# A change to a kernel

A Trainium2 kernel in raw Bass. Each change is traced through the code before it is run; then its result is given, and at the end why.

## The inputs

From the reference program:

~~~python
D_MODEL = 2048
BATCH = 1
SEQ = 256
DEPTH = 1
HEAD_DIM = 128
ROPE_THETA = 10000.0
Q_BLOCK = 128
LN_EPS = 1e-5
DEEPNORM_ALPHA = (2 * DEPTH) ** 0.25
DEEPNORM_BETA = (8 * DEPTH) ** -0.25
FFN_HIDDEN = 256 * ((8 * D_MODEL // 3 + 255) // 256)
NSA_HEADS = 8
NSA_KV_GROUPS = 2
NSA_HPG = NSA_HEADS // NSA_KV_GROUPS
CMP_BLOCK = 32
CMP_STRIDE = 16
CMP_HIDDEN = 2 * HEAD_DIM
SEL_BLOCK = 64
SEL_TOPK = 16
WIN = 512
DIL_PATTERNS = ((128, 1), (512, 4), (2048, 16))
N_DIL = len(DIL_PATTERNS)
DIL_HPG = 4
DIL_HEADS = N_DIL * DIL_HPG
NSA_Q_W = NSA_HEADS * HEAD_DIM
NSA_KV_W = NSA_KV_GROUPS * HEAD_DIM
NSA_GATE_W = NSA_HEADS * 3
DIL_W = DIL_HEADS * HEAD_DIM
IN_SIZES = (NSA_Q_W, NSA_KV_W, NSA_KV_W, NSA_KV_W, NSA_KV_W, NSA_KV_W, NSA_KV_W, NSA_GATE_W,
            DIL_W, DIL_W, DIL_W, D_MODEL, D_MODEL)
IN_WIDTH = sum(IN_SIZES)
BRANCH_A_W = NSA_HEADS * HEAD_DIM
BRANCH_B_W = DIL_HPG * HEAD_DIM
kernel_name = "hybrid_nsa_dilated_macaron_deepnorm"
~~~

The reference program's inputs, by name, type and shape:

~~~text
x: float32 [1, 256, 2048]
ffn1_w_gate: float32 [1, 2048, 5632]
ffn1_w_up: float32 [1, 2048, 5632]
ffn1_w_down: float32 [1, 5632, 2048]
ln_ffn1_g: float32 [1, 2048]
ln_ffn1_b: float32 [1, 2048]
w_in: float32 [1, 2048, 11288]
cmp_k_pos: float32 [1, 32, 128]
cmp_k_w1: float32 [1, 4096, 256]
cmp_k_w2: float32 [1, 256, 128]
cmp_v_pos: float32 [1, 32, 128]
cmp_v_w1: float32 [1, 4096, 256]
cmp_v_w2: float32 [1, 256, 128]
w_branch_a: float32 [1, 1024, 2048]
w_branch_b: float32 [1, 512, 2048]
w_o: float32 [1, 2048, 2048]
ln_mix_g: float32 [1, 2048]
ln_mix_b: float32 [1, 2048]
ffn2_w_gate: float32 [1, 2048, 5632]
ffn2_w_up: float32 [1, 2048, 5632]
ffn2_w_down: float32 [1, 5632, 2048]
ln_ffn2_g: float32 [1, 2048]
ln_ffn2_b: float32 [1, 2048]
~~~

## The kernel

This version passes the check below. Parts that the changes do not touch are left out, as marked.

~~~python
from contextlib import ExitStack
import numpy as np
import concourse.bass as bass
from concourse import mybir
F32 = mybir.dt.float32
F32R = mybir.dt.float32r
ALU = mybir.AluOpType
ACT = mybir.ActivationFunctionType
AX_X = mybir.AxisListType.X
P = 128
D = 2048
TOKENS = 256
TILES = TOKENS // P
HEAD = 128
HIDDEN = 5632
COLS = 512
KT = D // P
FT = HIDDEN // P
RING = 4
SLOT_KT = 2
SLOT = SLOT_KT * COLS
LAG = 2
BANKS = 4
OUT_PIECES = ((0, 1024), (1024, 1536), (1536, D))
# ... lines 25 to 30 stand in the diff
ALPHA = 2.0 ** 0.25
EPS = 1e-5
FFN_UNIT = 4.0
UNIT = (FFN_UNIT, 1.0, FFN_UNIT)
SCALE = HEAD ** -0.5
MASKED = -1e30
GU_CHUNKS = HIDDEN // COLS
GU_SLOTS = KT // SLOT_KT
DOWN_SLOTS = FT // SLOT_KT
OUT_CHUNKS = D // COLS
GROUPS = 2
HPG = 4
NSA_HEADS = GROUPS * HPG
CMP_BLOCK, CMP_STRIDE = 32, 16
N_CMP = (TOKENS - CMP_BLOCK) // CMP_STRIDE + 1
CMP_HIDDEN = 2 * HEAD
CMP_SLOTS = CMP_BLOCK // 4
N_BLK = GROUPS * N_CMP
WIDE = 66
PATTERNS = ((128, 1), (512, 4), (2048, 16))
NSA_GATES = NSA_HEADS * 3
W_GATE0 = 2560
GELU_C = (2.0 / np.pi) ** 0.5
DIL0 = W_GATE0 + NSA_GATES
MIX_ORDER = [("kv", 1024), ("kv", 1536), ("kv", 2048), ("q", 0), ("q", 512)]
for _p in range(3):
    MIX_ORDER += [("q", DIL0 + _p * 512), ("k", DIL0 + 1536 + _p * 512), ("v", DIL0 + 3072 + _p * 512)]
MIX_ORDER += [("gate", DIL0 + 4608 + _n * 512) for _n in range(8)]
CHUNK_BUF = [0, 1, 2, 3, 4, 5, 6, 7, 8, 9, 10, 11, 12, 13, 0, 1, 2, 5, 6, 7, 3, 4]
SPREAD_FROM, SPREAD = 4, 4
MIX_SEQ = [(_o, _s) for _o in range(SPREAD_FROM) for _s in range(8)]
for _n in range(4 * SPREAD):
    MIX_SEQ += [(SPREAD_FROM + _n // 4, 2 * _n % 8), (SPREAD_FROM + _n // 4, 2 * _n % 8 + 1), (("cmp", _n // 8), _n % 8)]
MIX_SEQ += [(_o, _s) for _o in range(SPREAD_FROM + SPREAD, len(MIX_ORDER)) for _s in range(8)]
MIX_SLOTS = len(MIX_SEQ)
CHUNK_END = {_o: _n for _n, (_o, _s) in enumerate(MIX_SEQ) if _s == 7}
ENDED = {_n: _o for _o, _n in CHUNK_END.items() if _o in range(len(MIX_ORDER))}
CMP_END = [CHUNK_END[("cmp", _v)] for _v in range(2)]
CMP_BANK = BANKS - 1
SLC, WINDOW, CMP, DIL = range(4)
Z_PIECES = ((0, 512), (512, 1024), (1024, 2048))
PIECES = 2 * SPLIT + KT // SLOT_KT - SPLIT
UNITS = [(SLC, 0, 44), (WINDOW, 0, 0), (SLC, 1, 0), (WINDOW, 1, 0), (CMP, 0, 0), (CMP, 1, 0),
         (DIL, 0, 86), (DIL, 1, 106), (DIL, 2, 131)]
CLASSES = 4
def by_class(u):
    kind, g, _ = UNITS[u]
    return kind == DIL and PATTERNS[g][1] % CLASSES == 0
def n_blocks(u):
    return 2 if UNITS[u][0] == CMP or by_class(u) else 3
class Plan:
    def __init__(self):
# ... lines 83 to 87 left out
def plan():
# ... lines 89 to 94 left out
    def ffn(f):
        for j in range(GU_SLOTS):
# ... lines 97 to 103 left out
    for j in range(GU_SLOTS):
# ... lines 105 to 189 left out
def build(nc, x, w1_gate, w1_up, w1_down, ln1_g, ln1_b, w_in, ck_pos, ck_w1, ck_w2, cv_pos, cv_w1, cv_w2,
          w_a, w_b, w_o, ln2_g, ln2_b, w2_gate, w2_up, w2_down, ln3_g, ln3_b, rope_c, masks_c, small_c, out):
    (w1_gate, w1_up, w1_down, ln1_g, ln1_b, w_in, ck_pos, ck_w1, ck_w2, cv_pos, cv_w1, cv_w2, w_a, w_b, w_o,
     ln2_g, ln2_b, w2_gate, w2_up, w2_down, ln3_g, ln3_b) = (
        a[0] for a in (w1_gate, w1_up, w1_down, ln1_g, ln1_b, w_in, ck_pos, ck_w1, ck_w2, cv_pos, cv_w1, cv_w2,
# ... lines 195 to 198 left out
    with ctx:
        def sb(name, shape, dt=F32, stack=ctx):
            return stack.enter_context(nc.sbuf_tensor(name, shape, dt))
        def sem(name):
            return ctx.enter_context(nc.semaphore(name))
# ... lines 204 to 213 left out
        raw = sb("raw", [P, RING, SLOT])
        w_hi = sb("w_hi", [P, RING, SLOT], F32R)
        w_lo = sb("w_lo", [P, RING, SLOT], F32R)
# ... lines 217 to 233 left out
        gate_t = sb("gate_t", [P, TILES, COLS], F32, over)
        hid = sb("hid", [P, TILES, COLS], F32, over)
        over.close()
        chunks_lo = sb("chunks_lo", [P, 8, TILES, COLS])
# ... lines 238 to 246 left out
        chunks_hi = sb("chunks_hi", [P, 6, TILES, COLS])
        rot_q = sb("rot_q", [P, TILES, COLS])
        rot_k = sb("rot_k", [P, TILES, COLS])
        rot_tmp = sb("rot_tmp", [P, TILES, COLS])
# ... lines 251 to 285 left out
        by_token = [nc.dram_tensor(f"by_token{v}", [TOKENS, COLS], F32, kind="Internal").ap() for v in range(3)]
# ... lines 287 to 291 left out
        raw_loaded = [sem(f"raw_loaded{r}") for r in range(RING)]
        hi_done = sem("hi_done")
        lo_done = sem("lo_done")
        slots_used = sem("slots_used")
        acc_emptied = [sem("acc_emptied0"), sem("acc_emptied1")]
        bank_filled = sem("bank_filled")
        bank_emptied = [sem(f"bank_emptied{b}") for b in range(BANKS)]
        hi_moved = sem("hi_moved")
        x_loaded = [sem(f"x_loaded{q}") for q in range(len(X_PARTS))]
        small_loaded = sem("small_loaded")
        consts_loaded = sem("consts_loaded")
        mix_consts_loaded = sem("mix_consts_loaded")
        cw2_loaded = sem("cw2_loaded")
        ln_nat_loaded = sem("ln_nat_loaded")
        resid_ready = sem("resid_ready")
        gate_tanh = sem("gate_tanh")
        var_ready = sem("var_ready")
        var_biased = sem("var_biased")
        std_ready = sem("std_ready")
        norm_ready = sem("norm_ready")
        first_half_affine = sem("first_half_affine")
        z_dve = sem("z_dve")
        z_act = sem("z_act")
        lo_pairs = sem("lo_pairs")
        stats_done = sem("stats_done")
        roped = sem("roped")
        blk_ready = sem("blk_ready")
        blk_rounded = sem("blk_rounded")
        blk_split = sem("blk_split")
        gelu_in = sem("gelu_in")
        gelu_tanh = sem("gelu_tanh")
        gelu_out = sem("gelu_out")
        folds_ready = sem("folds_ready")
        pads_zeroed = sem("pads_zeroed")
        wg_rounded = sem("wg_rounded")
        wg_split = sem("wg_split")
        max_ready = sem("max_ready")
        probs_ready = sem("probs_ready")
        o_ready = sem("o_ready")
        dil_shift = sem("dil_shift")
        v_saved = [sem("v_saved0"), sem("v_saved1")]
        v_by_class = [sem("v_by_class0"), sem("v_by_class1")]
        o_saved = sem("o_saved")
        o_by_class = sem("o_by_class")
        dil_exp = sem("dil_exp")
        ob_ready = sem("ob_ready")
        merged = sem("merged")
        dve_step = sem("dve_step")
        pool_step = sem("pool_step")
        out_ready = sem("out_ready")
        stored = sem("stored")
# ... lines 343 to 349 stand in the diff
        down_slot = [GU_CHUNKS * 2 * GU_SLOTS, 0]
        mix_slot = down_slot[0] + OUT_CHUNKS * DOWN_SLOTS
        tail_slot = mix_slot + MIX_SLOTS
        TAIL_SLOTS = OUT_CHUNKS * 6 + OUT_CHUNKS * GU_SLOTS
        gu_slot[1] = tail_slot + TAIL_SLOTS
        down_slot[1] = gu_slot[1] + GU_CHUNKS * 2 * GU_SLOTS
        ahead = [0, SPLIT]
        gu_acc = [0, 0]
        down_acc = [2 * GU_CHUNKS, 0]
        mix_acc = down_acc[0] + OUT_CHUNKS
        ab_acc = mix_acc + len(MIX_ORDER)
        o_acc = ab_acc + 2 * OUT_CHUNKS
        gu_acc[1] = o_acc + OUT_CHUNKS
        down_acc[1] = gu_acc[1] + 2 * GU_CHUNKS
        assert all(v % 4 == 0 for v in (*gu_slot, *down_slot, mix_slot, tail_slot))
        assert all(v % 2 == 0 for v in (*gu_acc, *down_acc, mix_acc, ab_acc, o_acc))
        def ring_turn(n0, i, per, s):
            return i * (per // RING) + (n0 + s) // RING + 1
        def load_slot(sp, src, n0, i, per, s):
            if not (isinstance(i, int) and n0 + i * per + s < RING):
                sp.wait_ge(lo_done, i * per + (n0 + s - RING + 1))
            r = (n0 + s) % RING
            dst = raw[:, r, :].rearrange("p (t n) -> p t n", n=src.shape[2])
            sp.dma_start(dst, src).then_inc(raw_loaded[r], 16)
        spare = {mix_slot: (act_hi, act_lo, KT // 2), gu_slot[1]: (oT_hi, oT_lo, 0)}
        LAST_SPARE = OUT_CHUNKS * DOWN_SLOTS - RING
        def weights(n0, s):
            if n0 in spare and s < SPARE:
                t, kt = spare[n0][s], spare[n0][2]
                return [t[:, kt + 4 * v:kt + 4 * v + 4, :].rearrange("p k n -> p (k n)") for v in range(2)]
            if n0 == down_slot[1] and s >= LAST_SPARE:
                e = s - LAST_SPARE
                t, kt = (act_hi, act_lo)[e // 2], e % 2 * (KT // 2)
                return [t[:, kt + 4 * v:kt + 4 * v + 4, :].rearrange("p k n -> p (k n)") for v in range(2)]
            r = (n0 + s - (SPARE if mix_slot <= n0 < gu_slot[1] else 2 * SPARE if n0 >= gu_slot[1] else 0)) % RING
            return w_hi[:, r, :], w_lo[:, r, :]
        def round_slot(act, n0, i, per, s):
            r = (n0 + s) % RING
            act.wait_ge(raw_loaded[r], ring_turn(n0, i, per, s) * 16)
            if n0 in spare and isinstance(i, int) and i == 0 and s < SPARE:
                act.wait_ge(slots_used, down_slot[0] if n0 == mix_slot else tail_slot + 6 * OUT_CHUNKS)
            elif n0 == down_slot[1] and s >= LAST_SPARE:
                act.wait_ge(slots_used, down_slot[1])
            elif n0 in spare and isinstance(i, int) and i == 0 and s < SPARE + RING:
                act.wait_ge(slots_used, n0 + s - RING + 1 - SPARE)
            elif not (isinstance(i, int) and n0 + i * per + s < RING):
                act.wait_ge(slots_used, i * per + (n0 + s - RING + 1))
            nc.scalar.activation(weights(n0, s if isinstance(i, int) and i == 0 else s + per)[0], raw[:, r, :],
                                 ACT.Copy).then_inc(hi_done, 1)
        def split_slot(dve, n0, i, per, s):
            r = (n0 + s) % RING
            hi, lo = weights(n0, s if isinstance(i, int) and i == 0 else s + per)
            dve.wait_ge(hi_done, i * per + (n0 + s + 1))
            nc.vector.tensor_tensor(lo, raw[:, r, :], hi.bitcast(F32), ALU.subtract).then_inc(lo_done, 1)
        def multiply_slot(pe, a_hi, a_lo, kt0, pair, first, last, n0, i, per, s, tiles=range(TILES)):
            b_hi, b_lo = weights(n0, s if isinstance(i, int) and i == 0 else s + per)
            outs = [(k, tile) for k in range(SLOT_KT) for tile in tiles]
            pe.wait_ge(hi_done, i * per + (n0 + s + 1))
            for k, tile in outs:
                o, at = acc[:, 2 * pair + tile, :], slice(tile * P, (tile + 1) * P)
                hi = b_hi[:, k * COLS:(k + 1) * COLS]
# ... lines 411 to 413 left out
            for k, tile in outs:
                o, at = acc[:, 2 * pair + tile, :], slice(tile * P, (tile + 1) * P)
                lo = b_lo[:, k * COLS:(k + 1) * COLS]
# ... lines 417 to 461 left out
        def round_pair(act, name, dst, scale=1.0):
            t = T[name]
            wait_filled(act, t)
            if name[0] == "oT" and name[1] >= 4:
                for d, v in zip(in_token_order(name, dst), by_class_in_bank(name)):
                    ins = nc.scalar.activation(d, v, ACT.Copy)
                ins.then_inc(hi_moved, 1)
                return
            nc.scalar.activation(dst, bank[:, t.bank, :], ACT.Copy, scale=scale).then_inc(hi_moved, 1)
# ... lines 471 to 488 left out
        w_gu = [(w1_gate, w1_up), (w2_gate, w2_up)]
        w_dn = [w1_down, w2_down]
        def rows(w):
            return w.rearrange("(t p) n -> p t n", p=P)
        def bank_use(name, i):
            return i + T[name].use
        mix_src = []
        for order, s in MIX_SEQ:
            if order not in range(len(MIX_ORDER)):
                w = (ck_w1, cv_w1)[order[1]]
                mix_src.append(rows(w)[:, 4 * s:4 * s + 4, :])
            else:
                col = MIX_ORDER[order][1]
                mix_src.append(rows(w_in)[:, 2 * s:2 * s + 2, col:col + COLS])
        for n in range(OUT_CHUNKS):
            for w, ns in ((w_a, 4), (w_b, 2)):
                mix_src += [rows(w)[:, 2 * s:2 * s + 2, n * COLS:(n + 1) * COLS] for s in range(ns)]
        for n in range(OUT_CHUNKS):
            mix_src += [rows(w_o)[:, 2 * s:2 * s + 2, n * COLS:(n + 1) * COLS] for s in range(8)]
        assert len(mix_src) == MIX_SLOTS + TAIL_SLOTS
        merge_at = {6 * n + 5 + 3: n for n in range(OUT_CHUNKS)}
        def gate_chunk(act, order):
            wait_acc_full(act, mix_slot + CHUNK_END[order] + 1)
            b = CHUNK_BUF[order]
            last = ("pv", 3, 1) if b < 3 else ("pv", 6, 1) if b >= 5 else ("qT", 5, 1)
            wait_filled(act, T[last])
            nc.scalar.activation(chunk_buf(order), acc_pair(mix_acc + order), ACT.Tanh, scale=0.5) \
                .then_inc(acc_emptied[(mix_acc + order) % 2], 1)
        def move_heads(act, name, t):
            u = name[1]
            wait_filled(act, t)
            src = bank[:, t.bank, :].rearrange("p (h n) -> p h n", n=P)
            dst = qT if name[0] == "qT" else kT
            if by_class(u):
                src = src.rearrange("p h (a r) -> p h a r", r=CLASSES)
                dst = dst.rearrange("p h (r t a) -> p t h a r", r=CLASSES, t=TILES)[:, name[2]]
            else:
                dst = dst[:, :, name[2] * P:(name[2] + 1) * P]
            nc.scalar.activation(dst, src, ACT.Copy).then_inc(bank_emptied[t.bank], 1)
        n_exps = [1 if kind == CMP else 2 * HPG for kind, _, _ in UNITS]
        exps_before = [sum(n_exps[:u]) for u in range(len(UNITS) + 1)]
        def exponentials(act, u, heads):
            kind = UNITS[u][0]
            if kind == CMP and heads.start:
                return
            act.wait_ge(max_ready, u + 1)
            if kind == CMP:
                v = s0[:, 0, 0:8 * N_CMP]
                nc.scalar.activation(v, v, ACT.Exp, scale=SCALE).then_inc(probs_ready, 1)
                return
            for e in heads:
                v = s0[:, e] if e < HPG else s1[:, e - HPG, 0:P] if by_class(u) else s1[:, e - HPG]
                nc.scalar.activation(v, v, ACT.Exp, bias=negmax[:, u, e:e + 1], scale=SCALE,
                                     accum_out=sums[:, u, e:e + 1]).then_inc(probs_ready, 1)
        block = ctx.enter_context(nc.Block())
        @block.sync
        def _(sp):
            def load_x(q):
# ... lines 547 to 556 stand in the diff
            def gu_chunk(f, i):
                for h in range(2):
# ... lines 559 to 566 stand in the diff
                            for q in ((1,), (2,), (), (3, 4))[s] if s < 4 else ():
                                load_x(q)
                            if s == 4:
                                load_vectors()
            def load_vectors():
                for v, a in enumerate((ln1_g, ln1_b, ln2_g, ln2_b)):
                    sp.dma_start(vec_rows[16 * v:16 * v + 16, :], a.rearrange("(t p) -> t p", p=P)) \
                        .then_inc(consts_loaded, 16)
                sp.dma_start(pos_rows[:, 0, :], ck_pos).then_inc(consts_loaded, 16)
                sp.dma_start(pos_rows[:, 1, :], cv_pos).then_inc(consts_loaded, 16)
            def ffn(f):
                gu_chunk(f, 0)
                if f == 0:
                    load_ln(0)
                with sp.Fori(1, GU_CHUNKS) as i:
                    gu_chunk(f, i)
                if f == 1:
                    sp.wait_ge(resid_ready, 2)
                    load_ln(2)
                with sp.Fori(0, 2) as i:
                    for c in range(2):
                        for s in range(DOWN_SLOTS):
                            src = rows(w_dn[f])[:, 2 * s:2 * s + 2, bass.ds(i * (2 * COLS) + c * COLS, COLS)]
                            load_slot(sp, src, down_slot[f], i, 2 * DOWN_SLOTS, c * DOWN_SLOTS + s)
            def load_ln(which):
                g, b = ((ln1_g, ln1_b), (ln2_g, ln2_b), (ln3_g, ln3_b))[which]
                for v, a in enumerate((g, b)):
                    sp.dma_start(ln_nat[:, v, :], a.rearrange("(a n) -> a n", a=1).broadcast_to([P, D])) \
                        .then_inc(ln_nat_loaded, 16)
            ffn(0)
            for pos in range(MIX_SLOTS + TAIL_SLOTS):
                load_slot(sp, mix_src[pos], mix_slot, 0, 0, pos)
                if pos == 4:
                    sp.wait_ge(slots_used, mix_slot)
                    sp.dma_start(rope[:, :, :, :], rope_c).then_inc(mix_consts_loaded, 16)
                    sp.dma_start(masks[:, :, :], masks_c).then_inc(mix_consts_loaded, 16)
                    sp.dma_start(small[:, 0:n_small], small_c[:, 0:n_small]).then_inc(mix_consts_loaded, 16)
                    sp.dma_start(wg_raw.rearrange("p (t n) -> p t n", n=NSA_GATES),
                                 rows(w_in)[:, :, W_GATE0:W_GATE0 + NSA_GATES]) \
                        .then_inc(mix_consts_loaded, 16)
                if pos == 32:
                    sp.wait_ge(resid_ready, 1)
                    for v, w in enumerate((ck_w2, cv_w2)):
                        sp.dma_start(cw2[:, v, :, :], w.rearrange("(t p) n -> p t n", p=P)) \
                            .then_inc(cw2_loaded, 16)
                for u in (7, 8):
                    g = UNITS[u][1]
                    c = mix_acc + 7 + 3 * g
                    if pos == CHUNK_END[7 + 3 * g] + LAG + RING + 2:
                        sp.wait_ge(acc_emptied[c % 2], c // 2 + 1)
                        sp.dma_start(by_token[g].rearrange("(t p) n -> p t n", p=P), chunk_buf(7 + 3 * g)) \
                            .then_inc(v_saved[g - 1], 16)
                    if pos == pl.at[("qT", u, 1)] + LAG + RING + 2:
                        wait_moved(sp, T[("qT", u, 1)])
                        sp.wait_ge(v_saved[g - 1], 16)
                        for r in range(2):
                            sp.dma_start(chunk_buf(5 + 3 * g)[64 * r:64 * r + 64], class_rows(by_token[g], r)) \
                                .then_inc(v_by_class[g - 1], 16)
                if pos == pl.at[("pv", 6, 1)] + LAG + RING + 1:
                    for tile in range(TILES):
                        wait_moved(sp, T[("pv", 6, tile)])
                    sp.wait_ge(probs_ready, exps_before[7])
                    sp.wait_ge(o_ready, 8)
                    sp.dma_start(by_token[0].rearrange("(t p) n -> p t n", p=P), o_dil[0]).then_inc(o_saved, 16)
                    for t, rows_ in zip(stats_by_token, (negmax, sums)):
                        sp.dma_start(t.rearrange("(t p) n -> p t n", p=P), rows_[:, 6].rearrange("p (t n) -> p t n", t=TILES)) \
                            .then_inc(o_saved, 16)
                if pos == pl.at[("pv", 6, 1)] + LAG + RING + 4:
                    sp.wait_ge(o_saved, 48)
                    for r in range(2):
                        half = slice(64 * r, 64 * r + 64)
                        sp.dma_start(o_b[half], class_rows(by_token[0], r)).then_inc(o_by_class, 16)
                        for t, rows_ in zip(stats_by_token, (negmax, sums)):
                            sp.dma_start(rows_[half, len(UNITS)].rearrange("p (t n) -> p t n", t=TILES), class_rows(t, r)) \
                                .then_inc(o_by_class, 16)
                if pos == MIX_SLOTS + 8:
                    wait_filled(sp, T[("oT", 5)])
                    load_ln(1)
            ffn(1)
            out_t = out[0].rearrange("(t p) d -> p t d", p=P)
            for n in range(TILES * len(OUT_PIECES)):
                tile, (lo, hi) = n // len(OUT_PIECES), OUT_PIECES[n % len(OUT_PIECES)]
                sp.wait_ge(out_ready, n + 1)
                sp.dma_start(out_t[:, tile, lo:hi], resid[:, tile, lo:hi]).then_inc(stored, 16)
            sp.wait_ge(stored, 16 * TILES * len(OUT_PIECES))
        @block.scalar
        def _(act):
            def gu_chunk(f, i, peel):
                per, c0 = 2 * GU_SLOTS, gu_acc[f]
# ... lines 656 to 663 stand in the diff
                        x_pairs(s)
                    if peel and f == 1 and SPLIT <= s < GU_SLOTS:
                        x_piece(1, s + SPLIT)
                    if s == GU_SLOTS - 1 + LAG:
                        act.wait_ge(slots_used, i * per + (gu_slot[f] + GU_SLOTS))
                        if not (peel and f == 0):
                            act.wait_ge(acc_emptied[1], i + (c0 // 2))
# ... lines 671 to 681 stand in the diff
                dst = hT_hi[:, bass.ds(i * 4 + (2 * half - 4), 2), :] if not isinstance(i, int) else \
                    hT_hi[:, i * 4 + 2 * half - 4:i * 4 + 2 * half - 2, :]
                nc.scalar.activation(dst, bank[:, half, :].rearrange("p (k n) -> p k n", k=2), ACT.Copy).then_inc(hi_moved, 1)
            def x_pairs(j):
                round_pair(act, ("x", 0, j), pair_of(act_hi, 2 * j))
            def x_piece(f, p):
                ln = 1 if f == 1 else 0
                t, kt, src, mid, tok = norm_piece(f, p)
                wait_filled(act, t)
                if p == 2 * SPLIT:
                    act.wait_ge(slots_used, (gu_slot[1] if ln else mix_slot) + SPARE)
                if ln or p >= 2:
                    act.wait_ge(lo_pairs, PIECES * ln + max(p - 1, 0))
                n = src.shape[1] // 2
                for k in range(2):
                    at = 32 * ln + kt + k
                    ins = nc.scalar.activation(mid[:, k], src[:, k * n:(k + 1) * n],
                                               ACT.Identity, bias=vecT[:, at + 16:at + 17], scale=vecT[:, at:at + 1])
                if p < 2 * SPLIT and p % 2 == 0:
                    ins.then_inc(first_half_affine, 1)
                    act.wait_ge(first_half_affine, SPLIT * ln + p // 2 + 1)
                else:
                    ins.then_inc(bank_emptied[t.bank], 1)
                    wait_moved(act, t)
                nc.scalar.activation(act_hi[:, kt:kt + 2, tok], mid, ACT.Copy).then_inc(hi_moved, 1)
            def down(f):
                for s in range(OUT_CHUNKS * DOWN_SLOTS):
                    round_slot(act, down_slot[f], 0, 0, s)
                    if s in (5, 6):
                        round_h(f, GU_CHUNKS, s - 5)
            def deviation(which, tile):
                act.wait_ge(var_ready, 2 * which + tile + 1)
                nc.scalar.activation(ln_s[:, 5, tile:tile + 1], mv[:, tile, 1:2], ACT.Sqrt,
                                     bias=ln_s[:, 6, which % 2:which % 2 + 1]).then_inc(std_ready, 1)
            def layer_norm_act(which):
                f, n0 = ("mix", 1)[which], (mix_slot, gu_slot[1])[which]
                for s in range(SPARE):
                    round_slot(act, n0, 0, 0, s)
                deviation(which, 0)
                round_slot(act, n0, 0, 0, 2)
                x_piece(f, 0)
                x_piece(f, 1)
                x_piece(f, 2)
                deviation(which, 1)
                x_piece(f, 3)
                round_slot(act, n0, 0, 0, 3)
                x_piece(f, 4)
                x_piece(f, 5)
                x_piece(f, 6)
                x_piece(f, 7)
            act.wait_ge(zeros_ready, 3)
# ... lines 733 to 741 left out
            for pos in range(MIX_SLOTS):
                if pos >= SPLIT:
                    round_slot(act, mix_slot, 0, 0, pos)
                if SPLIT <= pos < GU_SLOTS:
                    x_piece("mix", pos + SPLIT)
                if pos == 17:
                    act.wait_ge(mix_consts_loaded, 64)
                    nc.scalar.activation(wg_hi, wg_raw.rearrange("p (t n) -> p t n", n=NSA_GATES), ACT.Copy) \
                        .then_inc(wg_rounded, 1)
                if pos in (24, 30):
                    v = (pos - 24) // 6
                    act.wait_ge(blk_ready, v + 1)
                    nc.scalar.activation(blk_hi[v], blk[:, :, :, :].rearrange("p j g n -> p j (g n)"), ACT.Copy) \
# ... lines 755 to 761 left out
                for name in pl.by_pos.get(pos - LAG, ()):
                    t = T[name]
                    if name[0] in ("kcT", "vcT"):
                        wait_filled(act, t)
                        nc.scalar.activation(kcvcT[:, int(name[0] == "vcT")].rearrange("p g n -> p (g n)"),
                                             bank[:, t.bank, :], ACT.Copy).then_inc(bank_emptied[t.bank], 1)
                    elif name[0] == "gates":
                        wait_filled(act, t)
                        nc.scalar.activation(gate_sum, bank[0:2 * NSA_GATES, t.bank, 0:TOKENS], ACT.Copy) \
# ... lines 771 to 774 left out
                                             .rearrange("p (t n) -> p t n", t=TILES), ACT.Tanh, scale=0.5) \
                            .then_inc(bank_emptied[t.bank], 1)
                    elif name[0] == "kcmp":
                        wait_filled(act, t)
                        nc.scalar.activation(kcmpT[:, :], bank[:, t.bank, 0:GROUPS * N_CMP], ACT.Copy, scale=0.5) \
                            .then_inc(bank_emptied[t.bank], 1)
                    elif name[0] == "vcmp":
                        wait_filled(act, t)
                        nc.scalar.activation(vcmp[:, :, :], bank[0:N_CMP, t.bank, 0:GROUPS * HEAD]
                                             .rearrange("p (g n) -> p g n", g=GROUPS), ACT.Copy, scale=0.5) \
                            .then_inc(bank_emptied[t.bank], 1)
                    elif name[0] in ("qT", "kT"):
                        move_heads(act, name, t)
                    elif name[0] == "pv" and UNITS[name[1]][0] == DIL:
                        wait_filled(act, t)
                        p_ = UNITS[name[1]][1]
                        act.wait_ge(resid_ready, 1)
                        nc.scalar.activation(o_dil[p_][:, name[2], :], bank[:, t.bank, :], ACT.Copy) \
                            .then_inc(bank_emptied[t.bank], 1)
                    elif name[0] == "oT":
                        round_pair(act, name, pair_of(oT_hi, 2 * name[1]))
                if pos in exp_at:
                    exponentials(act, exp_at[pos], range(HPG))
                if pos - 1 in exp_at:
                    exponentials(act, exp_at[pos - 1], range(HPG, 2 * HPG))
                if pos == pl.at[("pv", len(UNITS) - 1, 1)] + LAG + 2:
                    act.wait_ge(dil_shift, 1)
                    nc.scalar.activation(dilw[:, 1], dilw[:, 0], ACT.Exp).then_inc(dil_exp, 1)
            for pos in range(TAIL_SLOTS):
                round_slot(act, tail_slot, 0, 0, pos)
                if pos == LAG - 1:
                    gate_chunk(act, len(MIX_ORDER) - 1)
                for d in range(2):
                    if pos - LAG - d in merge_at:
                        n = merge_at[pos - LAG - d]
                        round_pair(act, ("m", n, d), pair_of(act_hi, 4 * n + 2 * d), 0.5)
            layer_norm_act(1)
            gu_chunk(1, 0, True)
            with act.Fori(1, GU_CHUNKS) as i:
                gu_chunk(1, i, False)
            down(1)
            for tile in range(TILES):
                deviation(2, tile)
        @block.vector
        def _(dve):
            steps = [0]
            def link(ins):
                steps[0] += 1
                ins.then_inc(dve_step, 1)
                dve.wait_ge(dve_step, steps[0])
            def gu_chunk(f, i, peel):
                per = 2 * GU_SLOTS
# ... lines 827 to 834 stand in the diff
                        x_pairs(s)
                    if peel and f == 1 and SPLIT <= s < GU_SLOTS:
                        split_piece(1, s + SPLIT)
                    if f == 0 and peel and s == 11:
                        t = T[("setup",)]
                        wait_filled(dve, t)
                        nc.vector.tensor_copy(vecT[:, :], bank[:, t.bank, 0:128]).then_inc(bank_emptied[t.bank], 1)
                    if peel and f == 1 and s >= 10:
                        for step in ((0,), (1, 2), (3,), (4,), (5, 6), (7,))[s - 10]:
                            residual(1, step)
                    if not peel and s == 1:
                        up_half(f, i)
                    if not peel and s in (5, 6):
                        split_h(f, i, s - 5)
                    if s == GU_SLOTS - 1 + LAG:
                        dve.wait_ge(gate_tanh, i + (GU_CHUNKS * f + 1))
                        nc.vector.scalar_tensor_tensor(gate_t[:, :, :], gate_t[:, :, :], 1.0, acc_pair(0), ALU.add,
                                                       ALU.mult).then_inc(acc_emptied[0], 1)
            def up_half(f, i):
                per, c0 = 2 * GU_SLOTS, gu_acc[f]
                dve.wait_ge(slots_used, i * per + gu_slot[f])
                dve.wait_ge(acc_emptied[0], i + (c0 // 2))
                if not (isinstance(i, int) and i == 1):
                    dve.wait_ge(bank_filled, i * 2 + (T[("h", f, 0, 0)].k - 2))
                nc.vector.tensor_tensor(hid[:, :, :], gate_t[:, :, :], acc_pair(1), ALU.mult).then_inc(acc_emptied[1], 1)
            def split_h(f, i, half):
                dve.wait_ge(hi_moved, i * 2 + (moved[("h", f, 0, half)] + 1 - 2))
                if isinstance(i, int):
                    k0 = slice(i * 4 + 2 * half - 4, i * 4 + 2 * half - 2)
                else:
                    k0 = bass.ds(i * 4 + (2 * half - 4), 2)
                nc.vector.tensor_tensor(hT_lo[:, k0, :], bank[:, half, :].rearrange("p (k n) -> p k n", k=2),
                                        hT_hi[:, k0, :].bitcast(F32), ALU.subtract).then_inc(bank_emptied[half], 1)
            def x_pairs(j):
                split_pair(dve, ("x", 0, j), pair_of(act_lo, 2 * j), pair_of(act_hi, 2 * j))
            def split_piece(f, p):
                _, kt, _, mid, tok = norm_piece(f, p)
                dve.wait_ge(hi_moved, moved[("x", f, p)] + 1)
                nc.vector.tensor_tensor(act_lo[:, kt:kt + 2, tok], mid, act_hi[:, kt:kt + 2, tok].bitcast(F32),
                                        ALU.subtract).then_inc(lo_pairs, 1)
            def residual(which, step):
                c, part = divmod(step, 2)
                if step == 0:
                    wait_filled(dve, T[("x", "mix" if which == 0 else 1, 7)])
                    dve.wait_ge(ln_nat_loaded, 32 * (which + 1))
                v = resid[:, :, c * COLS:(c + 1) * COLS]
                w = ln_nat[:, part, c * COLS:(c + 1) * COLS].unsqueeze(1).broadcast_to([P, TILES, COLS])
                ins = nc.vector.tensor_tensor(v, v, w, (ALU.mult, ALU.add)[part])
                if step < 2 * OUT_CHUNKS - 1:
                    link(ins)
                else:
                    ins.then_inc(resid_ready, 1)
            def add_chunk(f, i, c, unit, n_slots, slot0, acc0):
                col = i * (2 * COLS) + c * COLS
                cs = slice(col, col + COLS) if isinstance(i, int) else bass.ds(col, COLS)
# ... lines 890 to 901 left out
            def sum_last(which, tile):
# ... lines 903 to 906 left out
                v = resid[:, tile, D - COLS:D]
# ... lines 908 to 914 left out
            def variance(which, tile):
                dve.wait_ge(stats_done, 6 * (which + 1))
                link(nc.vector.bn_stats(stats[:, tile, OUT_CHUNKS - 1, :], resid[:, tile, D - COLS:D]))
# ... lines 918 to 1151 left out
            for pos in range(MIX_SLOTS):
                if pos >= SPLIT:
                    split_slot(dve, mix_slot, 0, 0, pos)
                if SPLIT <= pos < GU_SLOTS:
# ... lines 1156 to 1261 left out
                        n = merge_at[pos - LAG - d]
                        kt = 4 * n + 2 * d
                        split_pair(dve, ("m", n, d), pair_of(act_lo, kt), pair_of(act_hi, kt), 0.5)
                o_pos = pos - 6 * OUT_CHUNKS - LAG
                if o_pos >= 0 and o_pos % 8 == 7:
                    c = o_pos // 8
                    if c == 0:
                        dve.wait_ge(resid_ready, 1)
                    add_chunk_static(c)
            layer_norm(1)
            gu_chunk(1, 0, True)
            with dve.Fori(1, GU_CHUNKS) as i:
                gu_chunk(1, i, False)
            down(1)
            for tile in range(TILES):
                last_norm(tile)
        @block.tensor
        def _(pe):
            def x_task(f, j):
                t = T[("x", f, j)]
                if f == 0:
                    if j == 0:
                        pe.wait_ge(small_loaded, 16)
                    if j < 2 or j % 2 == 0:
                        pe.wait_ge(x_loaded[j if j < 2 else j // 2 + 1], 16)
                wait_bank_free(pe, t)
                transpose_pair(resid, 2 * P * j, t.bank)
            def norm_task(f, j):
                t, ln = T[("x", f, j)], 1 if f == 1 else 0
                if j < SPLIT:
                    tile, q = divmod(j, 2)
                    pe.wait_ge(z_dve, 6 * ln + j + 1)
                    wait_bank_free(pe, t)
                    for k in range(4):
                        mm = nc.tensor.transpose(bank[:, t.bank, k * P:(k + 1) * P],
                                                 resid[:, tile, (4 * q + k) * P:(4 * q + k + 1) * P], ident)
                    mm.then_inc(bank_filled, 1)
                    return
                pe.wait_ge(z_dve, 6 * ln + 6)
                wait_bank_free(pe, t)
                transpose_pair(resid, 2 * P * j, t.bank)
            def keep_warm(n):
                for _ in range(n):
                    nc.tensor.matmul(bank[:, 3, 0:P], hid[:, 0, 0:P], hid[:, 0, 0:P], start=True, stop=True)
            def first_chunk(n0, c0):
                pe.wait_ge(zeros_ready, 1)
                keep_warm(WARM_START[0])
                x_task(0, 0)
                keep_warm(WARM_START[1])
                for s in range(GU_SLOTS):
                    wait_moved(pe, T[("x", 0, s)])
                    first_chunk_slot(s, c0 % 2)
# ... lines 1314 to 1332 stand in the diff
                        mm = nc.tensor.matmul(o, act_hi[:, 2 * s + k, at], b_lo[:, k * COLS:(k + 1) * COLS], start=False,
                                              stop=s == GU_SLOTS - 1 and k == SLOT_KT - 1)
                mm.then_inc(slots_used, 1)
            def first_chunk_by_tile(f, n0, c):
                ln = 1 if f == 1 else 0
                wait_acc_free(pe, c, 0, 2, 0)
                def slot(s, p, tiles):
                    pe.wait_ge(lo_pairs, PIECES * ln + p + 1)
                    multiply_slot(pe, act_hi, act_lo, 2 * s, c % 2, s == 0, s == GU_SLOTS - 1, n0, 0, 0, s, tiles)
                for s in range(SPLIT):
                    if s in (0, 3):
                        norm_task(f, 1 + s // 3)
                    slot(s, s, (0,))
                for s in range(SPLIT):
                    if s:
                        norm_task(f, 2 + s)
                    slot(s, SPLIT + s, (1,))
                for s in range(SPLIT, GU_SLOTS):
                    if s < SPLIT + 2:
                        norm_task(f, 2 + s)
                    slot(s, SPLIT + s, range(TILES))
            def by_tile(n, split=SPLIT):
                steps = [(s, range(TILES)) for s in range(n - split)]
                return steps + [(s, (tile,)) for tile in range(TILES) for s in range(n - split, n)]
            def h_task(f, i, half):
                t = T[("h", f, 0, half)]
                if half == 0:
                    pe.wait_ge(acc_emptied[1], i + (gu_acc[f] // 2))
                if not (isinstance(i, int) and i - 1 + t.use == 0):
                    pe.wait_ge(bank_emptied[half], i + (t.use - 1))
                transpose_pair(hid, 2 * P * half, half)
            def gu_chunk(f, i, peel):
                n0, per, c0 = gu_slot[f], 2 * GU_SLOTS, gu_acc[f]
                for h in range(2):
                    if peel and h == 0:
                        if f == 0:
                            first_chunk(n0, c0)
                            setup_task()
                        else:
                            first_chunk_by_tile(f, n0, c0)
                        continue
                    wait_acc_free(pe, c0, i, 2, h)
                    for s in range(GU_SLOTS):
                        multiply_slot(pe, act_hi, act_lo, 2 * s, h, s == 0, s == GU_SLOTS - 1, n0, i, per,
                                      h * GU_SLOTS + s)
                        if not peel and h == 0 and s == 3:
                            for half in range(2):
                                h_task(f, i, half)
            def setup_task():
                t = T[("setup",)]
                pe.wait_ge(consts_loaded, 16 * 6)
# ... lines 1384 to 1594 left out
            def cmp_slot(v, s, n):
# ... lines 1596 to 1602 left out
                pe.wait_ge(hi_done, n + 1)
# ... lines 1604 to 1610 left out
            for pos in range(GU_SLOTS, MIX_SLOTS):
# ... lines 1612 to 1692 left out
~~~

## The check

Each version is built for the chip and then run in the instruction-level simulator with its race detector on. The run must end, and the outputs must be finite and agree with the reference within bounds. A version can fail by a data race, a semaphore race, a deadlock, NaN or inf, wrong values, a read of memory that it has not written, or a refusal by the build. The simulator fills memory that was never written with NaN and refuses most reads of bytes that still belong to an earlier tile. The race detector takes semaphore waits and drains, with what follows from them, as order. Queue order serves between TensorE's matmuls and transposes, except in the row-tile case below; on another engine it does not order a compute instruction's write after an earlier compute instruction's read, whatever the distance. It also counts as data races, when nothing orders them, two engines on one PSUM bank and 32-partition quadrant, reads included; two matmuls from different row tiles of one tiling mode into one bank and quadrant; and two Pool instructions in which different Q7 cores both read or both write the same 16 partitions, the cores being counted from each operand's start partition. A wait on an engine's compute instruction covers its earlier compute instructions. Most reads of SBUF or PSUM bytes last written under another tensor's name are refused, padding included.

## Change 1, to the kernel above

~~~diff
--- before.py
+++ after.py
@@ -25,6 +25,7 @@
 LAST_SPLIT = 8
 WARM_START = (6, 5)
 X_FIRST = 2
+IN_HALVES = 2
 X_PARTS = ((0, 256), (256, 512), (512, 1024), (1024, 1536), (1536, D))
 SPLIT = 4
 SPARE = 2
@@ -343,7 +344,7 @@
         tile0_full = sem("tile0_full")
         tile0_summed = sem("tile0_summed")
         zeros_ready = sem("zeros_ready")
-        half_loaded = sem("half_loaded")
+        half_loaded = [sem(f"half_loaded{s}") for s in range(IN_HALVES)]
         half_rounded = sem("half_rounded")
         table_loaded = sem("table_loaded")
         gu_slot = [0, 0]
@@ -547,10 +548,10 @@
                 cs = slice(*X_PARTS[q])
                 sp.dma_start(resid[:, :, cs], x[0].rearrange("(t p) d -> p t d", p=P)[:, :, cs]) \
                     .then_inc(x_loaded[q], 16)
-            def first_weights():
-                src = rows(w1_gate)[:, 0:2, 0:COLS]
-                sp.dma_start(raw[:, 0, 0:COLS], src[:, 0, :]).then_inc(half_loaded, 16)
-                sp.dma_start(raw[:, 0, COLS:SLOT], src[:, 1, :]).then_inc(raw_loaded[0], 16)
+            def first_weights(s):
+                src = rows(w1_gate)[:, 2 * s:2 * s + 2, 0:COLS]
+                sp.dma_start(raw[:, s, 0:COLS], src[:, 0, :]).then_inc(half_loaded[s], 16)
+                sp.dma_start(raw[:, s, COLS:SLOT], src[:, 1, :]).then_inc(raw_loaded[s], 16)
             n_small = TILES * N_CMP + TILES
             load_x(0)
             sp.dma_start(ident, small_c[:, n_small:]).then_inc(small_loaded, 16)
@@ -559,8 +560,8 @@
                     for s in range(GU_SLOTS):
                         src = rows(w_gu[f][h])[:, 2 * s:2 * s + 2, bass.ds(i * COLS, COLS)]
                         peel = f == 0 and isinstance(i, int) and h == 0
-                        if peel and s == 0:
-                            first_weights()
+                        if peel and s < IN_HALVES:
+                            first_weights(s)
                         else:
                             load_slot(sp, src, gu_slot[f], i, 2 * GU_SLOTS, h * GU_SLOTS + s)
                         if peel:
@@ -656,8 +657,8 @@
                 for s in range(2 * GU_SLOTS):
                     if peel and f == 0 and s <= X_FIRST:
                         x_pairs(s)
-                    if peel and f == 0 and s == 0:
-                        first_round()
+                    if peel and f == 0 and s < IN_HALVES:
+                        first_round(s)
                     elif not (peel and s < ahead[f]):
                         round_slot(act, gu_slot[f], i, per, s)
                     if peel and f == 0 and X_FIRST < s < GU_SLOTS:
@@ -671,11 +672,11 @@
                         nc.scalar.activation(gate_t[:, :, :], acc_pair(0), ACT.Tanh, scale=0.5).then_inc(gate_tanh, 1)
                     if not peel and s in (5, 6):
                         round_h(f, i, s - 5)
-            def first_round():
-                act.wait_ge(half_loaded, 16)
-                nc.scalar.activation(w_hi[:, 0, 0:COLS], raw[:, 0, 0:COLS], ACT.Copy).then_inc(half_rounded, 1)
-                act.wait_ge(raw_loaded[0], 16)
-                nc.scalar.activation(w_hi[:, 0, COLS:SLOT], raw[:, 0, COLS:SLOT], ACT.Copy).then_inc(hi_done, 1)
+            def first_round(s):
+                act.wait_ge(half_loaded[s], 16)
+                nc.scalar.activation(w_hi[:, s, 0:COLS], raw[:, s, 0:COLS], ACT.Copy).then_inc(half_rounded, 1)
+                act.wait_ge(raw_loaded[s], 16)
+                nc.scalar.activation(w_hi[:, s, COLS:SLOT], raw[:, s, COLS:SLOT], ACT.Copy).then_inc(hi_done, 1)
             def round_h(f, i, half):
                 t = T[("h", f, 0, half)]
                 act.wait_ge(bank_filled, i * 2 + (t.k + 1 - 2))
@@ -827,8 +828,8 @@
                 for s in range(2 * GU_SLOTS):
                     if peel and f == 0 and s <= X_FIRST:
                         x_pairs(s)
-                    if peel and f == 0 and s == 0:
-                        dve.wait_ge(half_rounded, 1)
+                    if peel and f == 0 and s < IN_HALVES:
+                        dve.wait_ge(half_rounded, s + 1)
                     if not (peel and s < ahead[f]):
                         split_slot(dve, gu_slot[f], i, per, s)
                     if peel and f == 0 and X_FIRST < s < GU_SLOTS:
@@ -1314,19 +1315,21 @@
             def first_chunk_slot(s, pair):
                 b_hi, b_lo = w_hi[:, s % RING, :], w_lo[:, s % RING, :]
                 outs = [(acc[:, 2 * pair + tile, :], slice(tile * P, (tile + 1) * P)) for tile in range(TILES)]
-                if s == 0:
-                    pe.wait_ge(half_rounded, 1)
+                if s < IN_HALVES:
+                    pe.wait_ge(half_rounded, s + 1)
                 else:
                     pe.wait_ge(hi_done, s + 1)
                 for k in range(SLOT_KT):
-                    if k and s + 1 < GU_SLOTS:
+                    if k and 0 < s < GU_SLOTS - 1:
                         x_task(0, s + 1)
-                    if k and s == 0:
-                        pe.wait_ge(hi_done, 1)
+                    if k and s < IN_HALVES:
+                        pe.wait_ge(hi_done, s + 1)
                     hi = b_hi[:, k * COLS:(k + 1) * COLS]
                     for o, at in outs:
                         nc.tensor.matmul(o, act_hi[:, 2 * s + k, at], hi, start=s == 0 and k == 0, stop=False)
                         nc.tensor.matmul(o, act_lo[:, 2 * s + k, at], hi, start=False, stop=False)
+                if s == 0:
+                    x_task(0, 1)
                 pe.wait_ge(lo_done, s + 1)
                 for k in range(SLOT_KT):
                     for o, at in outs:
~~~

### Trace

1. The hunks, in order:
   - `IN_HALVES = 2` is a new module constant.
   - `half_loaded` becomes a list of two semaphores.
   - SP's `first_weights(s)` loads two halves into `raw[:, s, ...]` and increments `half_loaded[s]` and `raw_loaded[s]`.
   - SP's chunk loop calls it for slots 0 and 1 instead of slot 0 only.
   - ACT's chunk loop calls `first_round(s)` for slots 0 and 1.
   - `first_round(s)` writes `w_hi[:, s, ...]` in two pieces and increments `half_rounded`, then `hi_done`.
   - DVE waits `half_rounded >= s + 1` before the split, for s = 0 and 1.
   - PE's `first_chunk_slot` waits `half_rounded` first and `hi_done` at k = 1 for slots 0 and 1. `x_task(0, 1)` moves behind the high matmuls of slot 0.

2. Names and legality. The printed uses of `half_loaded` are in `first_weights` and `first_round`, and both now index it. The list has two members and s takes 0 and 1. The count of semaphores grows by one. The printed list is below the 256 hardware semaphores on the core that the Trainium skill gives, of which some are reserved. No tensor is added, so there is no space question.

3. SP, trip by trip.
   - At s = 0, `src = rows(w1_gate)[:, 0:2, 0:COLS]`, the same as before.
   - At s = 1 it is rows 2:4. `src[:, 0, :]` is [128, 512] and goes to `raw[:, 1, 0:512]`; `src[:, 1, :]` goes to `raw[:, 1, 512:1024]`. This equals the old layout, in which `dst` was viewed as `(t n)` with n = 512.
   - At s = 2, `load_slot` runs as before.
   - The guard `peel = f == 0 and isinstance(i, int) and h == 0` keeps this to the first gate chunk, so `w1_gate` is the right source.
   - The old call for s = 1 had no wait, because `n0 + i * per + s < RING` holds for 1 < 4. Nothing is lost there.
   - The calls of `load_x` hang off the later `if peel:` and still run for s = 0 and 1.

4. Do the counts of `raw_loaded[1]` still agree with later turns? Turn 1 adds 16 from the second half only, because the first half goes to `half_loaded[1]`. Slot 5 is turn 2, and `ring_turn` gives 0 + 5 // 4 + 1 = 2, so it waits for 32. It gets 16 from turn 1 and 16 from its own load. The load of slot 5 waits `lo_done >= 2`, which follows ACT's wait on `raw_loaded[1]` at 16. No two DMAs in flight share the semaphore, and each semaphore serves one DMA per wait.

5. ACT.
   - At s = 0: `x_pairs(0)`, then `first_round(0)`, giving `half_rounded` = 1 and `hi_done` = 1.
   - At s = 1: `x_pairs(1)`, then `first_round(1)`, giving `half_rounded` = 2 and `hi_done` = 2.
   - At s = 2: `x_pairs(2)`, then the `elif` with `ahead[0]` = 0 runs `round_slot` for slot 2, giving `hi_done` = 3.

   So `hi_done` still rises by one per slot. At f = 1, or in the loop body, `peel and f == 0` is false and the old branch is taken. The activation operands are 512-wide slices of `raw` and `w_hi`, the same form that slot 0 already had.

6. DVE.
   - At s = 1: `x_pairs(1)`, wait `half_rounded >= 2`, then `split_slot` with `hi_done >= 2`. It reads all 1024 columns of `raw[:, 1]` and `w_hi[:, 1]`.
   - Is the first half ordered before that read? ACT waited on `half_loaded[1]` before its first copy. The wait on `hi_done` covers ACT's earlier copy as well, and the `half_rounded` wait names it directly.
   - The chain DMA, ACT, DVE is complete for both halves.

7. PE, slot 0. It waits `half_rounded >= 1` and multiplies k = 0 from `w_hi[:, 0, 0:512]`. At k = 1 the condition `0 < s` is false, so no transpose runs there. It waits `hi_done >= 1` and multiplies k = 1. Then `if s == 0: x_task(0, 1)` runs, before `pe.wait_ge(lo_done, s + 1)`.

   PE, slot 1. It waits `half_rounded >= 2`, which only the second `first_round` reaches, and multiplies `w_hi[:, 1, 0:512]`. At k = 1 it does `x_task(0, 2)`, waits `hi_done >= 2` and multiplies the second half. The low part waits `lo_done >= 2`.

   Slots 2 to 6 keep `hi_done >= s + 1` and issue x tasks 3 to 7; slot 7 issues none. Every x task from 1 to 7 is issued once and in the old order, so the sequence of `bank_filled` increments is unchanged.

8. Can the later position of `x_task(0, 1)` close a cycle?
   - ACT's `x_pairs(1)` needs it. PE reaches it after `hi_done >= 1`, which ACT gives in `first_round(0)`, earlier on its queue.
   - It also needs `x_loaded[1]`, whose DMA SP issues with no wait after slot 0's weights.
   - DVE's `x_pairs(1)` comes after its split of slot 0, so `lo_done` = 1 is not blocked by it.
   - PE's slot 1 opens with `wait_moved` on x 1, then `half_rounded` 2. ACT gives that after `x_pairs(1)`, whose transposes PE has already issued.
   - ACT's `x_pairs(2)` needs `x_task(0, 2)`, which PE issues after `half_rounded` 2, already given.
   - At slot 2, `hi_done` 3 follows `x_pairs(2)`, which is fed.

   The chain advances through each of these waits.

9. Are `act_hi` and `act_lo` ready for the earlier start of slot 1? Slot 1 used to wait for `hi_done >= 2`, and now it starts on `half_rounded >= 2`. `wait_moved(pe, T[("x", 0, s)])` still stands before the call. Its body is left out, but in `x_piece` it follows an increment of `bank_emptied[t.bank]`. ACT's own `x_pairs(1)` precedes `first_round(1)` in any case, so the high half does not depend on the moved wait. For the low half, that same `wait_moved` line is unaltered, and slot 0 relied on it with the same half wait.

10. PSUM. The moved transposes write `bank`, while the matmuls accumulate in `acc`. The Trainium skill says that a clear by the first matmul covers only its own 2 KiB bank and quadrants, so transposes in another bank leave the accumulation bits alone. `start` stays true only at s = 0 and k = 0. Both streams are on TensorE, whose matmuls the skill states complete in program order.

11. Reuse of ring slot 1. SP's load of slot 5 waits `lo_done >= 2`, after DVE's full read and, through `hi_done`, both reads by ACT. ACT's write of `w_hi[:, 1]` for slot 5 waits `slots_used >= 2`, set by PE's last low matmul of slot 1, which followed DVE's split through `lo_done`. Both halves are covered.

12. Weighing. No fault was found. The riskiest access is PE's read of `w_hi[:, 1, 0:512]` before `hi_done` = 2, closed by `pe.wait_ge(half_rounded, s + 1)`. The riskiest move is `x_task(0, 1)`, closed by `first_round(0)`, which gives the `hi_done >= 1` ahead of it and stands before `x_pairs(1)` on ACT's queue. The left-out body of `wait_moved` carries a small remainder of doubt. The forecast is that the version passes.

Verdict before the run: it passes the check (chance of passing: 94 in 100).

### Result

The version passed the check.

## Why change 1 passed

A near version failed with a semaphore race:

~~~text
SemaphoreRace: Activation (I-1614) waits for semaphore $167 half_loaded >= 16, which can be met by SP (I-54) (incremented it to 16) and also by SP (I-57) (incremented it to 32): on hardware the wait may pass after either.
~~~

From that version to this one:

~~~diff
--- before.py
+++ after.py
@@ -345,5 +345,5 @@
         tile0_summed = sem("tile0_summed")
         zeros_ready = sem("zeros_ready")
-        half_loaded = sem("half_loaded")
+        half_loaded = [sem(f"half_loaded{s}") for s in range(IN_HALVES)]
         half_rounded = sem("half_rounded")
         table_loaded = sem("table_loaded")
@@ -551,5 +551,5 @@
             def first_weights(s):
                 src = rows(w1_gate)[:, 2 * s:2 * s + 2, 0:COLS]
-                sp.dma_start(raw[:, s, 0:COLS], src[:, 0, :]).then_inc(half_loaded, 16)
+                sp.dma_start(raw[:, s, 0:COLS], src[:, 0, :]).then_inc(half_loaded[s], 16)
                 sp.dma_start(raw[:, s, COLS:SLOT], src[:, 1, :]).then_inc(raw_loaded[s], 16)
             n_small = TILES * N_CMP + TILES
@@ -674,5 +674,5 @@
                         round_h(f, i, s - 5)
             def first_round(s):
-                act.wait_ge(half_loaded, 16 * (s + 1))
+                act.wait_ge(half_loaded[s], 16)
                 nc.scalar.activation(w_hi[:, s, 0:COLS], raw[:, s, 0:COLS], ACT.Copy).then_inc(half_rounded, 1)
                 act.wait_ge(raw_loaded[s], 16)
~~~

The easiest place to break was the signal for the two half loads, of which that of slot 1 is new. SP issues the half load of slot 1 without any wait, so it can be in flight beside that of slot 0. The list `half_loaded = [sem(f"half_loaded{s}") for s in range(IN_HALVES)]`, with `.then_inc(half_loaded[s], 16)` and `act.wait_ge(half_loaded[s], 16)`, gives each load its own counter. Every wait for 16 then has one DMA that can meet it.

The near version kept one `half_loaded` and waited for `16 * (s + 1)`. Its message says that the wait for 16 can be met by SP's I-54, raising it to 16, or by I-57, raising it to 32. These are likely the first halves of slots 0 and 1.

The message says that the wait may pass after either, and the Trainium skill gives the reason: a DMA's completion is counted by up to 16 engines that finish independently, so two DMAs in flight on one semaphore can fill a count before the first has landed. ACT could then copy `raw[:, 0, 0:COLS]` too early; that harm on a chip is not run. `half_rounded` may stay one semaphore, because both increments come from ACT's in-order copies.

The trace in hindsight. The forecast was right. The near miss turned on one semaphore per half load: step 2 noted the two members, and step 4, while recounting `raw_loaded[1]`, wrote that "No two DMAs in flight share the semaphore". The trace never asked directly what a shared `half_loaded` would do, and step 12 named the `half_rounded` read as the riskiest instead.

The recounted numbers hold: turn 2 and 32 for slot 5, `lo_done >= 2`, `slots_used >= 2`, and x tasks 1 to 7 once each. Step 9 rested on the left-out body of `wait_moved`; the pass settles that doubt, and the deadlock question of step 8, for the simulator only.

To carry over. When a load that signals its own semaphore is repeated for a second slot without a wait between the two, check that each DMA in flight that is waited for by itself has its own semaphore; scaling the wait to a multiple of 16 on a shared one does not tell them apart.
